# A change to a kernel

A Trainium2 kernel in raw Bass. Each change is traced through the code before it is run; then its result is given, and at the end why.

## The inputs

From the reference program:

~~~python
D_MODEL = 1024
BATCH = 1
SEQ = 512
DEPTH = 1
MOBA_HEADS = 8
MOBA_HEAD_DIM = 64
MOBA_BLOCK = 256
MOBA_TOPK = 3
MOBA_Q_CHUNK = 16
MOBA_WIDTH = MOBA_HEADS * MOBA_HEAD_DIM
DIFF_HEADS = 4
DIFF_HEAD_DIM = 64
DIFF_Q_BLOCK = 128
DIFF_WIDTH = DIFF_HEADS * 2 * DIFF_HEAD_DIM
N_BRANCHES = 2
IN_COLS = 3 * MOBA_WIDTH + 3 * DIFF_WIDTH + N_BRANCHES * D_MODEL
D_FF = -(-8 * D_MODEL // (3 * 256)) * 256
NORM_EPS = 1e-6
SUBLN_EPS = 1e-5
ALIBI_MAX_BIAS = 8.0
NEG = -1e30
CHUNK = 64
N_MEM = 256
MEM_HEADS = 4
MEM_HEAD_DIM = D_MODEL // MEM_HEADS
MIX_WIDTH = D_MODEL
HG_WIDTH = MIX_WIDTH // 2
HG_HEADS = 4
HG_HEAD_DIM = HG_WIDTH // HG_HEADS
SB_WIDTH = MIX_WIDTH - HG_WIDTH
SB_HEADS = 8
SB_HEAD_DIM = SB_WIDTH // SB_HEADS
SB_BLOCK = 128
D_FF_2 = 2816
IN_COLS_2 = 4 * HG_WIDTH + 3 * SB_WIDTH
EPS = 1e-6
_drawn_inputs = setup_inputs
def setup_inputs(seed=0):
    out = dict(first_inputs(seed))
    for name, value in second_inputs(seed + 1).items():
        if name != "x":
            out[name + "_2"] = value
    return out
def setup_inputs(seed=0):
    import zlib
    import numpy as np
    out = dict(_drawn_inputs(seed))
    spreads = {}
    factors = {'lam_q1': 8.0,
     'ffn1_norm_2': 8.0,
     'mix_norm_2': 4.5,
     'hg_gnorm_2': 8.0,
     'sb_gnorm_2': 46.897,
     'mem_q_norm_2': 8.0,
     'mem_kv_norm_2': 8.0,
     'ffn2_norm_2': 25.719}
    for name, (base, spread) in spreads.items():
        noise = np.random.default_rng([zlib.crc32(name.encode()), seed]).standard_normal(out[name].shape)
        drawn = base * np.exp(spread * noise) if base else spread * noise
        out[name] = __import__('jax').numpy.asarray(drawn.astype(out[name].dtype))
    for name, factor in factors.items():
        out[name] = (out[name] * factor).astype(out[name].dtype)
    return out
~~~

## The kernel

This version passes the check below. Parts that the changes do not touch are left out, as marked.

~~~python
import math
from contextlib import ExitStack
import numpy as np
import concourse.bass as bass
from concourse import mybir
F32 = mybir.dt.float32
F32R = mybir.dt.float32r
U32 = mybir.dt.uint32
ALU = mybir.AluOpType
ACT = mybir.ActivationFunctionType
AX = mybir.AxisListType
P = 128
T = 512
D = 1024
KD = D // P
# ... lines 16 to 22 left out
NEG = -1.0e30
EARLY = 3
SUMMED = (1, 2)
EXPLOG = 6
# ... lines 27 to 32 stand in the diff
GAINS = (("norm_mix_pre_g", 8), ("norm_mix_post_g", 8), ("norm_ffn_pre_g", 8), ("norm_ffn_post_g", 8),
         ("ffn1_norm_2", 8), ("mix_norm_2", 8), ("mem_q_norm_2", 8), ("mem_kv_norm_2", 8), ("ffn2_norm_2", 8),
         ("final_norm_2", 8), ("diff_subln_g", 1), ("hg_gnorm_2", 4), ("sb_gnorm_2", 4), ("lb", 8))
# ... lines 36 to 45 left out
class Signals:
    def __init__(self):
        self.handle, self.count, self.value = {}, {}, {}
    def inc(self, name, key=None, by=1):
        n = self.count[name] = self.count.get(name, 0) + by
        if key is not None:
            self.value[name, key] = n
        return self.handle.get(name), by
    def at(self, name, key):
        return self.handle.get(name), self.value.get((name, key), 0)
    def last(self, name):
        return self.handle.get(name), self.count.get(name, 0)
class Gate:
    def __init__(self, engine):
        self.engine, self.passed = engine, {}
    def wait_ge(self, sem, value):
        if sem is not None and self.passed.get(sem.name, 0) < value:
            self.passed[sem.name] = value
            self.engine.wait_ge(sem, value)
class Blank:
    def wait_ge(self, *a, **k):
        return self
# ... lines 68 to 71 left out
class Ring:
    def __init__(self, items):
        self.free = [(i, ()) for i in items]
        self.slot, self.after = {}, {}
    def take(self, key):
        self.slot[key], self.after[key] = self.free.pop(0)
    def give(self, key, *after):
        assert all(i != self.slot[key] for i, _ in self.free)
        self.free.append((self.slot[key], after))
# ... lines 81 to 84 left out
class Plan:
# ... lines 86 to 88 left out
        self.tiles, self.banks = Ring(range(NTILE)), Ring(range(8))
        self.n_dma = self.n_split = 0
        self.held, self.hfree, self.gfree = {}, (), ()
        self.run()
    def step(self, *a):
        self.steps.append(a)
# ... lines 95 to 105 left out
    def mtiles(self, specs, xs, banks, cols=T, ahead=True, before=None):
# ... lines 107 to 117 left out
    def bank(self, key):
        self.banks.take(key)
        return key
    def square(self, acc, c, src, cols, ev):
# ... lines 122 to 129 left out
        done = ("acc_last", acc) if c == KD - 1 else ("acc", (acc, c))
# ... lines 131 to 133 left out
        key = ("n", gen)
# ... lines 135 to 145 left out
    def rstd(self, key, acc, ev, ones, eps, cols=T):
# ... lines 147 to 159 left out
    def end_norm(self, gen, *after):
        self.hfree = (("mm", len(self.weights) - 1),)
        self.tiles.give(("R", ("n", gen)), *after)
    def normed(self, gen, key, bank, mm, scale=1.0, func=None):
# ... lines 164 to 168 left out
    def hgroup(self, gen, ps, before=None):
        banks = [self.bank(("pb", key)) for key, *_ in ps]
# ... lines 171 to 179 left out
    def split_tile(self, src, ev, buf, gen, n):
        self.step("split_tile", src, ev, buf, gen, n, self.gfree if buf == "G" else self.hfree)
    def scores(self, u, i, q, k):
        slope = [DIFF_S[u - 4]] * 2 if u >= 4 else MOBA_S[2 * u:2 * u + 2]
        free = [self.held.get(("L", half), ()) for half in range(2)]
        for half in range(2):
            self.bank(("sc", (u, half), i))
# ... lines 187 to 196 stand in the diff
    def values(self, u, halves, v, bank, evs):
        for j in range(4):
            for h, cols, buf in halves:
                self.step("values", (u, h), j, v, cols, buf, bank, evs[h][j])
    def softmax_unit(self, u, q, k, vr):
        diff = u >= 4
        for half in range(2):
            self.tiles.take(("bias", (u, half)))
        self.scores(u, 3, q, k)
        self.scores(u, 2, q, k)
        for half in range(2):
            self.step("peak", (u, half), half, 0)
        yield
        for half in range(2):
# ... lines 211 to 216 left out
        for half in range(2):
            self.tiles.give(("bias", (u, half)), ("lg", ((u, half), 0)))
        for half in range(2):
            self.step("peak", (u, half), half, 1)
        yield "first"
        for half in range(2):
            self.step("exps", (u, half), half, 1)
        for part in range(2):
# ... lines 225 to 230 left out
        bank = ("ub", u)
# ... lines 232 to 240 left out
            self.tiles.give(v[0], ("vl", (u, 0)))
# ... lines 242 to 260 left out
            self.tiles.give(v[0], ("vl", (u, 1)))
            self.split_tile(bank, ("vl", (u, 1)), "G", 0, u)
# ... lines 263 to 268 left out
    def pipeline(self, units, tail=(), rest=False):
        running = []
        def step():
            for r in sorted(running, key=lambda r: {"first": 0, None: 1, "last": 2}[r[1]]):
                r[1] = next(r[0], running)
            running[:] = [r for r in running if r[1] is not running]
        for projections, stages in units:
            done = []
# ... lines 277 to 287 left out
    def ffn(self, gen, gate, g0, up, u0, down, evac, third0):
        R = None
        for n, (f0, nf) in enumerate(THIRDS):
            G = third0 + n
# ... lines 292 to 328 left out
        free = self.hfree
        for c, (t, ev) in enumerate(outs):
# ... lines 331 to 342 left out
        mm, = self.mtiles([("mem_w_kv_2", 0, KD, c0)], ("M", 0, 0), [b], 256, ahead=ahead)
# ... lines 344 to 346 left out
        for d, (b, mm) in enumerate(made):
# ... lines 348 to 350 left out
        free = self.hfree
        def evac(mt, b, mm, part=0, last=True):
# ... lines 353 to 419 left out
    def first_block(self, turn):
# ... lines 421 to 431 left out
        mem = self.memory_in()
# ... lines 433 to 441 left out
        def unit(u):
            base = 128 * u if u < 4 else 1536 + 128 * (u - 4)
            ps = [(("q", u), "w_in", base, 0.125), (("k", u), "w_in", base + 512), (("vr", u), "w_in", base + 1024)]
            def project(i):
                if u == 0 and i == 2:
                    gate(*early[0])
                    return None
                if u == 0 and i == 0:
                    return self.hgroup(0, ps[0:2], lambda: next(turn, None))
                if u == 0:
                    more_consts()
                    return self.hgroup(0, ps[2:3])
                if u == 4 and i == 2:
                    more_small()
                if (ORDER.index(u), i) in MEM_AT:
                    next(mem, None)
                return self.hgroup(0, [ps[i]])
            return [lambda i=i: project(i) for i in range(3)], lambda done: self.softmax_unit(u, *done)
        self.pipeline([unit(u) for u in ORDER], [lambda g=g: gate(*g) and None for g in early[1:]])
        for _ in mem:
# ... lines 462 to 470 left out
        for mt in range(KD):
# ... lines 472 to 482 left out
            last = mt == KD - 1
# ... lines 484 to 506 left out
        def evac(third, mt, b, mm):
            key = ("o", 2, mt)
            if third == 0:
                self.tiles.take(key)
            self.step("down", key, third, b, mm)
            ev = ("dn", (mt, third))
            self.banks.give(b, ev)
            if third == 2:
                outs.append((key, ev))
# ... lines 516 to 560 stand in the diff
        self.split_tile(("y", key), ("y", key), "G", 7, 4 + u)
        self.tiles.give(("y", key), ("xl", ("G", 7, 4 + u)))
    def prepare(self, u, n, q, f):
        self.tiles.take(("E", u, n))
        self.step("prepare", u, n, q, f)
    def level(self, u, n):
# ... lines 567 to 612 left out
        bank = self.bank(("gub", u))
        mm = ("go", u)
# ... lines 615 to 619 left out
        ev = self.square(("g", u), 0, bank, T, mm)
# ... lines 621 to 626 left out
        self.tiles.give(g, ("og", u))
# ... lines 628 to 630 left out
        free = self.held.get(("L", u % 2), ())
# ... lines 632 to 655 left out
    def second_block(self):
        self.half_ffn(2, "ffn1_w_gu_2", "ffn1_w_down_2", COL["mix_norm_2"], 4)
        self.out_gate = [None] * 4
        self.mem_v = [None] * 4
        made = {}
        def project(key, c0, *how):
            return self.hgroup(3, [(key, "w_in_2", c0, *how)])
        def out_gate(u):
            self.out_gate[u], = project(("og", u), 1536 + u * P, 1.0, "Silu")
        def gated(u):
            c = u * P
            return ([lambda: project(("gq", u), c), lambda: project(("gf", u), 512 + c, 1.0, "Sigmoid"),
# ... lines 668 to 675 stand in the diff
                self.memory_pair(("mv", u), [made[u, 0], made[u, 1]])
                self.mem_v[u] = (("mv", u), ("mp", (("mv", u), 1)))
# ... lines 678 to 685 stand in the diff
                if u < 3 and d == 1:
                    turned(u)
                if u == 3 and d == 0:
                    half(3, 0)
                return self.hgroup(4, [(("mqr", u, d), "mem_w_q_2", u * 256 + d * P, 0.0625)])
            return [lambda d=d: project(d) for d in range(2)], lambda done: self.memory_unit(u, *done)
        step = self.pipeline([memory(u) for u in range(4)], [lambda: half(3, 1)], True)
# ... lines 693 to 725 left out
        for _ in range(EARLY):
# ... lines 727 to 730 left out
class Homes:
    def __init__(self, plan, mem):
        self.plan, self.mem = plan, mem
    def tile(self, key):
        return self.mem["TS"][:, self.plan.tiles.slot[key], :]
    def bank(self, key):
        return self.mem["PS"][self.plan.banks.slot[key]]
# ... lines 738 to 740 left out
        if src in self.plan.tiles.slot:
            return self.tile(src)
        if src in self.plan.banks.slot:
            return self.bank(src)
        return self.bank(src[0])[:, src[1] * 256:(src[1] + 1) * 256]
    def tile_free(self, key):
        return self.plan.tiles.after[key]
    def bank_free(self, key):
        return self.plan.banks.after[key]
# ... lines 750 to 753 left out
def blocks(ap, h):
    return ap.rearrange("p (m h) -> p m h", h=h)
def pieces(j):
    return slice(PO[j], PO[j] + P * (4 - j))
def turned(m, bk, parts):
    n = sum(P * (4 - j) for _, j, _ in parts)
    if parts[0][2] != parts[-1][2]:
        return m["PTB"][:, :, pieces(2)], bk.rearrange("p (a n) -> p a n", a=2)
# ... lines 762 to 772 stand in the diff
    def wait_all(events):
        for ev in events:
            g.wait_ge(*sg.at(*ev))
    def gain0():
        bk = at.bank("gain0")
        g.wait_ge(*sg.at("ident", 0))
        g.wait_ge(*sg.at("d_first", 0))
        e.transpose(bk[:, 0:KD], at.tile("gain0")[0:KD, 0:P], ident[0:KD, 0:KD]).then_inc(*sg.inc("g0", 0))
    def gain1():
# ... lines 782 to 784 left out
        wait_all(at.bank_free("gain1"))
        e.transpose(at.bank("gain1")[:, 0:n], at.tile("small")[0:n, 0:P], ident[0:n, 0:n]).then_inc(*sg.inc("g1", 0))
# ... lines 787 to 789 left out
        bk, f = at.bank(("tx", c)), (c % 2) * P
# ... lines 791 to 798 left out
        bk = at.bank(("mt", c))
# ... lines 800 to 805 left out
    def mm(gid, k):
        n, cnt, xs, banks, cols, kt = plan.groups[gid]
        xh, xl = at.x_hi(xs, k, cols), at.x_lo(xs, k, cols)
        for i in range(cnt):
# ... lines 810 to 820 left out
            last = e.matmul(bk, wh, xl, start=False, stop=k == kt - 1)
# ... lines 822 to 833 left out
        bk = at.bank(("stat", key))
# ... lines 835 to 838 left out
    def turn(src, ev, dst, n):
        bk, t = at.bank(("tb", dst)), at.tile(src)
        g.wait_ge(*sg.at(*ev))
        wait_all(at.bank_free(("tb", dst)))
# ... lines 843 to 845 left out
    def scores(u, i, slope, q, k, free):
# ... lines 847 to 849 left out
        for half in range(2):
            s = slice(64 * half, 64 * half + 64)
# ... lines 852 to 864 stand in the diff
        n = P * (4 - j)
        vt = at.tile(v[0]).rearrange("p (j f) -> p j f", f=P)[:, j, cols]
        if j == 0:
            g.wait_ge(*sg.at(*v[1]))
            wait_all(at.bank_free(bank))
        g.wait_ge(*sg.at(*ev))
# ... lines 871 to 895 stand in the diff
        wait_all(at.bank_free(("lv", u, n)))
        for i in range(4):
            s = slice(i * P, (i + 1) * P)
            right = blocks(E[:, s], 2 * H)[:, :, H:2 * H]
            out = blocks(bk[:, i * 64:(i + 1) * 64], H)
            o = e.matmul(out, E[:, s], right, start=True, stop=True)
        o.then_inc(*sg.inc("lv", (u, n)))
    def diagonal(u, q, f):
        bk, F, Q = at.bank(("dg", u)), at.tile(f[0]), at.tile(q[0])
        g.wait_ge(*sg.at("kk", u))
        g.wait_ge(*sg.at(*q[1]))
        wait_all(at.bank_free(("dg", u)))
# ... lines 908 to 912 left out
        bk, K, V = at.bank(("kv", u)), at.tile(kt[0]), at.tile(v[0])
# ... lines 914 to 921 left out
        bk, V, St, B, At = at.bank(("gub", u)), at.tile(v[0]), at.tile(("St", u)), at.tile(("B", u)), m["AT"][:, u % 2, :]
# ... lines 923 to 933 left out
        bk, kv = at.bank(("ms", u, p)), at.tile(("mk", u))
# ... lines 935 to 944 left out
    def memory_probs(u, j, free):
        bk, L = at.bank(("mj", u, j)), m["L"][u % 2]
# ... lines 947 to 951 left out
    def memory_values(u, d, v):
        bk, V, PT = at.bank(("mo", 2 * u + d)), at.tile(v[0]), m["PT"][u % 2]
        g.wait_ge(*sg.at(*v[1]))
        wait_all(at.bank_free(("mo", 2 * u + d)))
# ... lines 956 to 959 left out
    def finish():
        bk, acc = at.bank("fin"), at.tile(("n", 6))
        g.wait_ge(*sg.at("acc_last", ("n", 6)))
        wait_all(at.bank_free("fin"))
        for j in range(4):
            o = e.matmul(bk[:, j:j + 1], acc[:, j * P:(j + 1) * P], m["onesD"][:, 0:1], start=True, stop=True)
# ... lines 966 to 972 stand in the diff
        if kind in todo:
            todo[kind](*a)
def scalar_program(e, sg, plan, m):
    g, at = Gate(e), Homes(plan, m)
    G, S, X = m["G"], m["SM"], m["X"]
    tables = []
    def wait_all(events):
        for ev in events:
            g.wait_ge(*sg.at(*ev))
# ... lines 982 to 1001 left out
        bk, r = at.bank(("stat", key))[:, 0:cols], at.tile(("R", key))[:, 0:cols]
# ... lines 1003 to 1006 left out
        e.activation(r, bk, ACT.Ln, bias=m["eps"][:, eps:eps + 1], scale=4.0).then_inc(*sg.inc("rs"))
        g.wait_ge(*sg.last("rs"))
        e.activation(r, r, ACT.Exp, scale=-0.5).then_inc(*sg.inc("rs", key))
# ... lines 1010 to 1027 left out
    def memory_hi(c, a):
# ... lines 1029 to 1032 left out
        e.activation(m["MH"][:, n, :], at.bank(("mt", c))[:, a * 256:(a + 1) * 256], ACT.Copy, scale=G[:, g0:g0 + 1]).then_inc(
            *sg.inc("xh", ("M", 0, n)))
    def small_terms():
        explog()
        g.wait_ge(*sg.at("st_a", 0))
        e.activation(S[:, 4:12], S[:, 4:12], ACT.Exp).then_inc(*sg.inc("st_b", 0))
        g.wait_ge(*sg.at("lam", 0))
        e.activation(S[:, 26:28], S[:, 24:26], ACT.Exp).then_inc(*sg.inc("st_b", 1))
    def exps(key, half, part):
        st, L = m["ST"][:, half, :], m["L"][half]
        explog()
        g.wait_ge(*sg.at("ng", (key, part)))
        for i in PARTS[part]:
# ... lines 1046 to 1073 stand in the diff
        wait_all(at.tile_free(("lf", u)))
        e.activation(at.tile(("lf", u)), at.tile(f[0]), ACT.Ln).then_inc(*sg.inc("lf", u))
    def prepare(u, n, q, f):
# ... lines 1077 to 1079 left out
        e.activation(E, E, ACT.Exp).then_inc(*sg.inc("ee", (u, n)))
    def k_decay(u, f):
# ... lines 1082 to 1084 left out
        e.activation(E, E, ACT.Exp).then_inc(*sg.inc("ee", (u, 7)))
    def q_decay(u, q, free):
# ... lines 1087 to 1095 left out
    def memory_scores(u, p, q0, q1, free, tot):
        L, st, bk = m["L"][u % 2], m["ST"][:, u % 2, :], at.bank(("ms", u, p))
# ... lines 1098 to 1100 left out
        for a in range(2):
            i = 2 * p + a
            o = e.activation(L[:, i * 256:(i + 1) * 256], bk[:, a * 256:(a + 1) * 256], ACT.Exp,
                             bias=st[:, 4 + i:5 + i], accum_out=st[:, 8 + i:9 + i])
# ... lines 1105 to 1109 left out
    def finish():
        r, bk = m["ST"][:, 0, 0:4], at.bank("fin")
        explog()
        g.wait_ge(*sg.at("fin", 0))
        e.activation(r, bk[:, 0:4], ACT.Ln, bias=m["eps"][:, 0:1], scale=4.0).then_inc(*sg.inc("fr"))
        g.wait_ge(*sg.last("fr"))
        e.activation(r, r, ACT.Exp, scale=-0.5).then_inc(*sg.inc("fr", 0))
# ... lines 1117 to 1119 left out
    def store(c):
        if c in (1, 4):
            y = at.tile(("ot", c)).rearrange("p (i f) -> p i f", f=P)
            g.wait_ge(*sg.at("fR", 0))
            for j in range(4):
# ... lines 1125 to 1132 stand in the diff
            todo[kind](*a)
def vector_program(e, sg, plan, m):
    g, at = Gate(e), Homes(plan, m)
    G, S, X = m["G"], m["SM"], m["X"]
    def wait_all(events):
        for ev in events:
            g.wait_ge(*sg.at(*ev))
# ... lines 1140 to 1145 left out
    def small_terms():
# ... lines 1147 to 1177 left out
            e.tensor_copy(m["identr"], m["ident"])
            g.wait_ge(*sg.at("upper", 0))
            e.tensor_copy(m["negmask"], m["AT"][:, 0, 0:P]).then_inc(*sg.inc("mask", 0))
# ... lines 1181 to 1199 left out
        bk, R, a = at.bank(("stat", key))[:, 0:cols], at.tile(("R", key))[:, 0:cols], at.tile(("Ra", key))[:, 0:cols]
# ... lines 1201 to 1206 left out
        e.scalar_tensor_tensor(R, a, 3.0, R, ALU.subtract, ALU.mult, reverse0=True).then_inc(*sg.inc("R", key))
# ... lines 1208 to 1216 left out
        e.tensor_tensor(m[buf + "L"][:, n, :], at.view(src), m[buf + "H"][:, n, :].bitcast(F32), ALU.subtract).then_inc(
            *sg.inc("xl", (buf, gen, n)))
# ... lines 1219 to 1235 left out
        for half in range(2):
# ... lines 1237 to 1240 left out
            e.tensor_tensor_reduce(out=m["L"][half][:, rows_of(i)], in0=at.bank(("sc", key, i))[:, 0:n],
                                   in1=at.tile(("bias", key))[:, 384 - i * P:T], scale=1.0, scalar=-3.0e38,
                                   op0=ALU.add, op1=ALU.max, accum_out=m["ST"][:, half, i:i + 1]).then_inc(*sg.inc("lg", (key, i)))
# ... lines 1244 to 1247 left out
    def scaled(key, half, part):
        st, L, c = m["ST"][:, half, :], m["L"][half], PARTS[part][-1]
# ... lines 1250 to 1255 left out
        o.then_inc(*sg.inc("nw", (key, part)))
    def combine(key, half, part):
        st, L, c = m["ST"][:, half, :], m["L"], PARTS[part][-1]
        v = st[:, 12 + c:14 + c]
        g.wait_ge(*sg.at("small", 0))
        g.wait_ge(*sg.at("ex", (key, part)))
        e.reciprocal(v, st[:, 8 + c:10 + c]).then_inc(*sg.inc("rc", (key, part)))
        g.wait_ge(*sg.at("rc", (key, part)))
        e.tensor_scalar(v, v, S[:, 29:30], None, ALU.mult).then_inc(*sg.inc("cs", (key, part)))
        g.wait_ge(*sg.at("cs", (key, part)))
        g.wait_ge(*sg.at("nw", ((key[0], 0), part)))
        for i in PARTS[part]:
# ... lines 1268 to 1274 stand in the diff
            wait_all(free)
            e.tensor_copy(dst, src).then_inc(*sg.inc("ptv", (u, name)))
    def head_norm(key, bank, mm, gcol):
        g.wait_ge(*sg.at("R", key))
        g.wait_ge(*sg.at(*mm))
        wait_all(at.tile_free(("y", key)))
# ... lines 1281 to 1296 left out
    def down(key, third, b, mm):
# ... lines 1298 to 1302 left out
        else:
            g.wait_ge(*sg.at("dn", (mt, third - 1)))
            e.tensor_tensor(t, at.bank(b), t, ALU.add).then_inc(*sg.inc("dn", (mt, third)))
    def post(gen, c, t, ev, gcol):
# ... lines 1307 to 1313 left out
        e.tensor_tensor(X[:, c, :], X[:, c, :], y, ALU.add).then_inc(*sg.inc("x", (gen, c)))
    def add_x(gen, mt, b, mm, scale, before, part):
        g.wait_ge(*sg.at(*mm))
# ... lines 1317 to 1339 stand in the diff
        g.wait_ge(*sg.at("small", 0))
        e.tensor_scalar(F, F, S[:, 20 + u:21 + u], S[:, 16 + u:17 + u], ALU.mult, ALU.add).then_inc(*sg.inc("ff", u))
        g.wait_ge(*sg.at("lf", u))
        e.tensor_scalar(F, F, -1.0, 1.0, ALU.mult, ALU.add).then_inc(*sg.inc("kk", u))
        g.wait_ge(*sg.at("const", 0))
        wait_all(at.tile_free(("B", u)))
        e.tensor_tensor_scan(B, m["reset"], lf, 0.0, ALU.mult, ALU.add).then_inc(*sg.inc("dB", u))
    def prepare(u, n, q, f):
        H = LEVELS[n]
# ... lines 1349 to 1354 left out
    def level(u, n, free):
        H = LEVELS[n]
        mk = blocks(m["masks"][:, n, :].bitcast(U32), 2 * H)[:, :, H:2 * H].unsqueeze(1).to_broadcast([P, 4, P // (2 * H), H])
        dst = m["AT"][:, u % 2, :].rearrange("p (i m h) -> p i m h", i=4, h=2 * H)[:, :, :, H:2 * H]
        src = at.bank(("lv", u, n))[:, 0:256].rearrange("p (i m h) -> p i m h", i=4, h=H)
# ... lines 1360 to 1365 left out
    def k_decay(u, f):
# ... lines 1367 to 1374 left out
    def q_decay(u, q, free):
# ... lines 1376 to 1380 left out
        bk, St, tot = at.bank(("kv", u)), at.tile(("St", u)), m["ST"][:, u % 2, 0:4]
# ... lines 1382 to 1389 left out
    def out_gate(u, gate, gev):
        y = at.tile(("y", ("g", u)))
        g.wait_ge(*sg.at("y", ("g", u)))
        g.wait_ge(*sg.at(*gev))
        e.tensor_tensor(y, y, at.tile(gate), ALU.mult).then_inc(*sg.inc("og", u))
    def memory_scores(u, p, q0, q1, free, tot):
        st, bk = m["ST"][:, u % 2, :], at.bank(("ms", u, p))
# ... lines 1397 to 1401 left out
    def memory_scaled(u):
        L, st = m["L"][u % 2], m["ST"][:, u % 2, :]
# ... lines 1404 to 1415 left out
    def finish_r():
        R, a, bk = m["ST"][:, 0, 0:4], m["ST"][:, 0, 4:8], at.bank("fin")
        g.wait_ge(*sg.at("fr", 0))
        e.scalar_tensor_tensor(a, R, 4.0, R, ALU.mult, ALU.mult).then_inc(*sg.inc("fv"))
        g.wait_ge(*sg.last("fv"))
        e.scalar_tensor_tensor(a, bk[:, 0:4], 1e-6, a, ALU.add, ALU.mult).then_inc(*sg.inc("fv"))
        g.wait_ge(*sg.last("fv"))
        e.scalar_tensor_tensor(R, a, 3.0, R, ALU.subtract, ALU.mult, reverse0=True).then_inc(*sg.inc("fR", 0))
    def store(c):
        if c not in (1, 4, 2, 6):
# ... lines 1426 to 1428 left out
            e.tensor_tensor(y, y, m["ST"][:, 0, 0:4].unsqueeze(2).to_broadcast([P, 4, P]), ALU.mult).then_inc(*sg.inc("ov", c))
    todo = dict(gain0=gain0, gain1=gain1, small_terms=small_terms, consts=consts, split=split, turn_x=turn_x, feed=feed,
# ... lines 1431 to 1437 stand in the diff
        if kind in todo:
            todo[kind](*a)
def pool_program(e, sg, plan, m):
    g, at = Gate(e), Homes(plan, m)
    def wait_all(events):
        for ev in events:
            g.wait_ge(*sg.at(*ev))
    def fill(ap, value):
        e.memset(ap, value).then_inc(*sg.inc("fill"))
        g.wait_ge(*sg.last("fill"))
    def select(ap, op, value, base, pattern, mult):
        return e.affine_select(out=ap, in_=ap, compare_op=op, fill=value, base=base, pattern=pattern, channel_multiplier=mult)
    def first_consts():
        fill(m["ident"], 0.0)
        select(m["ident"], ALU.not_equal, 1.0, 0, [[-1, P]], 1).then_inc(*sg.inc("ident", 0))
        e.memset(m["onesD"], 1.0 / D)
        e.memset(m["eps"][:, 0:1], 4.0e-6)
        e.memset(m["eps"][:, 1:2], 4.0e-5).then_inc(*sg.inc("ones", 0))
    def consts(i):
        if i == 0:
            e.iota(m["Dm"], [[1, T]], base=-384, channel_multiplier=-1, allow_small_or_imprecise_dtypes=True).then_inc(*sg.inc("fill"))
            g.wait_ge(*sg.last("fill"))
# ... lines 1460 to 1477 stand in the diff
            n = i - 3
            H = LEVELS[n]
            mk, nb = m["masks"][:, n, :], P // (2 * H)
            fill(mk, 1.0)
            for pattern, base, mult in (([[-2 * H, nb], [0, 2 * H]], 0, 1), ([[2 * H, nb], [0, 2 * H]], H - 1, -1),
                                        ([[0, nb], [1, 2 * H]], -H, 0)):
                select(blocks(mk, 2 * H), ALU.is_ge, 0.0, base, pattern, mult).then_inc(*sg.inc("fill"))
                g.wait_ge(*sg.last("fill"))
            if i == 9:
                g.wait_ge(*sg.at("mask", 0))
                e.memset(m["AT"][:, 0, :], 0.0)
                e.memset(m["AT"][:, 1, :], 0.0).then_inc(*sg.inc("const", 0))
# ... lines 1490 to 1513 left out
    def prepare(u, n, q, f):
        H = LEVELS[n]
# ... lines 1516 to 1521 left out
    def k_decay(u, f):
# ... lines 1523 to 1532 left out
    todo = dict(first_consts=first_consts, consts=consts, square_add=square_add, scores=scores, merge=merge, gate_r=gate_r,
                prepare=prepare, k_decay=k_decay, store=store)
# ... lines 1535 to 1537 left out
def sync_program(e, sg, plan, m, dram, out):
    g, at = Gate(e), Homes(plan, m)
# ... lines 1540 to 1542 left out
    def wait_all(events):
        for ev in events:
            g.wait_ge(*sg.at(*ev))
    def rows(name):
# ... lines 1547 to 1565 left out
    def weight_dma(n):
        name, k0, kt, c0 = plan.weights[n]
        src = dram[name].rearrange("(c p) n -> p c n", p=P)[:, k0:k0 + kt, c0:c0 + P]
# ... lines 1569 to 1585 left out
def program(nc, dram, out):
    with ExitStack() as ctx:
        def sb(name, shape, dt=F32):
            return ctx.enter_context(nc.sbuf_tensor(name, shape, dt))
        mem = {}
        mem["RAW"] = sb("RAW", [P, NRAW, KD, P])
        mem["WH"] = sb("WH", [P, NSPL, KD, P], F32R)
        mem["WL"] = sb("WL", [P, NSPL, KD, P], F32R)
        for n in ("HH", "HL", "GH", "GL"):
            mem[n] = sb(n, [P, KD, T], F32R)
        for n in ("MH", "ML"):
            mem[n] = sb(n, [P, KD, 256], F32R)
# ... lines 1598 to 1608 stand in the diff
        mem["masks"] = sb("masks", [P, len(LEVELS), P])
        for n in ("Dm", "reset"):
            mem[n] = sb(n, [P, T])[:, :]
        mem["G"] = sb("G", [P, 128])
        mem["eps"] = sb("eps", [P, 2])
        mem["SM"] = sb("SM", [P, 32])
# ... lines 1615 to 1617 left out
        sg = Signals()
# ... lines 1619 to 1624 left out
        sg.handle = {name: ctx.enter_context(nc.semaphore(f"s_{name}")) for name in sg.count}
        sg.count = {}
        block = ctx.enter_context(nc.Block())
        @block.tensor
        def _(eng):
            tensor_program(eng, sg, plan, mem)
        @block.scalar
        def _(eng):
            scalar_program(eng, sg, plan, mem)
        @block.vector
        def _(eng):
            vector_program(eng, sg, plan, mem)
        @block.gpsimd
        def _(eng):
            pool_program(eng, sg, plan, mem)
        @block.sync
        def _(eng):
# ... lines 1642 to 1664 left out
~~~

## The check

Each version is built for the chip and then run in the instruction-level simulator with its race detector on. The run must end, and the outputs must be finite and agree with the reference within bounds. A version can fail by a data race, a semaphore race, a deadlock, NaN or inf, wrong values, a read of memory that it has not written, or a refusal by the build. The simulator fills memory that was never written with NaN and refuses most reads of bytes that still belong to an earlier tile.

## Change 1, to the kernel above

~~~diff
--- before.py
+++ after.py
@@ -27,6 +27,9 @@
 AHEAD = 3
 GROUPS = ((0, 2), (2, 1), (3, 1), (4, 1), (5, 1), (6, 1), (7, 1))
 LO = [0, 128, 384, 768]
+STICK = (((3, 0), (3, 1)), ((2, 0), (2, 1), (1, None)))
+SLO = [0, 512, 128, 768]
+FAR = -2.0 ** 100
 PARTS = ((3, 2), (1, 0))
 PO = [0, 512, 1024, 896]
 LAM_INIT = 0.8 - 0.6 * math.exp(0.0)
@@ -187,10 +190,10 @@
         self.step("scores", u, i, slope, q, k, free)
         for half in range(2):
             self.banks.give(("sc", (u, half), i), ("lg", ((u, half), i)))
-    def turn_probs(self, u, name, parts, ev):
+    def turn_probs(self, u, name, parts, ev, lo=LO):
         bank = self.bank(("tp", u, name))
         free = [e for _, _, PT in parts for e in self.held.get(("PT", PT), ())]
-        self.step("turn_probs", u, name, parts, ev, free)
+        self.step("turn_probs", u, name, parts, ev, free, lo)
         done = ("ptv" if name in "bde" else "pta", (u, name))
         self.banks.give(bank, done)
         return done
@@ -516,45 +519,38 @@
                 state.append(self.square("oacc2", mt, key, T, ev))
         self.ffn(1, "w_gate", 0, "w_up", 0, "w_down", evac, 1)
         self.post_norm(2, outs, "oacc2", state[-1], COL["norm_ffn_post_g"], COL["ffn1_norm_2"], (2, 3))
-    def stick_map(self, u, half, q, k):
-        key = (u, half)
-        free = self.held.get(("PT", half), ())
-        for j in range(4):
-            self.bank(("sk", key, j))
-            self.step("stick_map", key, j, half, q, k, free)
-    def later_sums(self, u, half):
-        self.tiles.take(("S", (u, half)))
-        self.step("later_sums", (u, half), half)
-    def stick_weights(self, u, half):
-        key = (u, half)
-        free = self.held.get(("L", half), ())
-        for j in range(4):
-            self.step("stick_weights", key, j, half, free)
-            self.banks.give(("sk", key, j), ("sw", (key, j)))
-        self.tiles.give(("S", key), ("sm", (key, 3)))
-        self.held["PT", half] = (("sm", (key, 3)),)
+    def stick_part(self, u, part, q, k):
+        free = [self.held.get(("L", half), ()) for half in range(2)]
+        for b in STICK[part]:
+            self.bank(("sk", u, b))
+        self.step("stick_part", u, part, q, k, free)
+        for b in STICK[part]:
+            self.banks.give(("sk", u, b), ("ls", (u, b)))
     def stick_unit(self, u, q, k, vr):
-        self.stick_map(u, 0, q, k)
+        self.stick_part(u, 0, q, k)
         v = self.turn(*vr, ("tv", u), 4)
-        self.later_sums(u, 0)
-        yield
-        self.stick_weights(u, 0)
-        yield
-        self.stick_map(u, 1, q, k)
-        self.tiles.give(q[0], ("sk", ((u, 1), 3)))
-        self.tiles.give(k[0], ("sk", ((u, 1), 3)))
-        self.later_sums(u, 1)
-        yield
-        self.stick_weights(u, 1)
-        yield
-        bank = self.bank(("tub", u))
-        key, mm = ("t", u), ("vl", (("t", u), 1))
-        self.values(key, [(0, slice(0, 64), ("L", 0)), (1, slice(64, P), ("L", 1))], v, bank,
-                    [[("sw", ((u, half), j)) for j in range(4)] for half in range(2)])
-        self.held["L", 0] = self.held["L", 1] = (mm,)
+        yield
+        self.step("stick_exp", u, 0)
+        self.stick_part(u, 1, q, k)
+        self.tiles.give(q[0], ("sk", (u, STICK[1][-1])))
+        self.tiles.give(k[0], ("sk", (u, STICK[1][-1])))
+        yield
+        yield
+        self.step("stick_exp", u, 1)
+        yield
+        key, ev = ("t", u), ("sw", (u, 1))
+        a = self.turn_probs(key, "a", [(0, 0, 0)], ev, SLO)
+        b = self.turn_probs(key, "b", [(0, 1, 0), (0, 3, 0)], ev, SLO)
+        c = self.turn_probs(key, "c", [(1, 0, 1)], ev, SLO)
+        d = self.turn_probs(key, "d", [(1, 1, 1), (1, 3, 1)], ev, SLO)
+        e = self.turn_probs(key, "e", [(0, 2, 0), (1, 2, 1)], ev, SLO)
+        self.held["L", 0] = self.held["L", 1] = (("tp", (key, "e")),)
+        yield
+        bank, mm = self.bank(("tub", u)), ("vl", (key, 1))
+        self.values(key, [(0, slice(0, 64), ("PT", 0)), (1, slice(64, P), ("PT", 1))], v, bank, [[a, b, e, b], [c, d, e, d]])
+        self.held["PT", 0] = self.held["PT", 1] = (mm,)
         self.tiles.give(v[0], mm)
         ev = self.square(key, 0, bank, T, mm)
-        yield
         yield
         self.rstd(key, key, ev, "blk", 0)
         self.head_norm(key, bank, mm, COL["sb_gnorm_2"] + u)
@@ -668,8 +664,8 @@
                      lambda: project(("gi", u), 1024 + c)], lambda done: self.gated_unit(u, *done))
         def stick(u):
             c = u * P
-            return ([lambda: out_gate(u), lambda: project(("tq", u), 2048 + c, 0.125), lambda: project(("tk", u), 2560 + c),
-                     lambda: project(("ti", u), 3072 + c)], lambda done: self.stick_unit(u, *done))
+            return ([lambda: out_gate(u)] * (u < 3) + [lambda: project(("tq", u), 2048 + c, 0.125), lambda: project(("tk", u), 2560 + c),
+                                                       lambda: project(("ti", u), 3072 + c)], lambda done: self.stick_unit(u, *done))
         def half(u, d):
             made[u, d] = self.memory_mtile(D + u * 256 + d * P)
             if d:
@@ -678,8 +674,8 @@
         def turned(u):
             self.mem_v[u] = self.turn(*self.mem_v[u], ("mvt", u), 4)
         step = self.pipeline([f(u) for u in range(4) for f in (gated, stick)],
-                             [lambda u=u, d=d: half(u, d) for u in range(3) for d in range(2)], True)
-        self.end_norm(3, ("pj", ("ti", 3)))
+                             [lambda: out_gate(3)] + [lambda u=u, d=d: half(u, d) for u in range(3) for d in range(2)], True)
+        self.end_norm(3, ("pj", ("og", 3)))
         self.out_proj(4, "w_out_2", 7, COL["mem_q_norm_2"], [step])
         def memory(u):
             def project(d):
@@ -762,11 +758,15 @@
     return m["PT"][parts[0][2]][:, PO[parts[0][1]]:PO[parts[0][1]] + n], bk[:, 0:n]
 def rows_of(i):
     return slice(LO[i], LO[i] + P * (i + 1))
-def later(N, S, j):
-    def at(i, t, n=1):
-        return N[:, PO[i] + (t - i) * P:PO[i] + (t - i + n) * P]
-    return [[(1, at(1, 1), "ns", 1), (2, S[:, P:3 * P], "s2", None)], [(2, at(2, 2), "ns", 2), (3, S[:, 0:P], "s0", None)],
-            [(3, at(3, 3), "ns", 3)], []][j]
+def stick_rows(b):
+    i, half = b
+    return {3: [(half, 3, 0)], 2: [(half, 0, 0), (half, 2, P)], 1: [(0, 1, 0), (1, 1, 256)]}[i]
+def stick_view(m, bk, b, cut):
+    i, half = b
+    if half is None:
+        return m["LB"][:, :, SLO[1]:SLO[1] + 256 - cut], bk.rearrange("p (a n) -> p a n", a=2)[:, :, 0:256 - cut]
+    c = SLO[3] if i == 3 else SLO[0]
+    return m["L"][half][:, c:c + T - cut], bk[:, 0:T - cut]
 def tensor_program(e, sg, plan, m):
     g, at = Gate(e), Homes(plan, m)
     ident = m["ident"]
@@ -852,13 +852,13 @@
             wait_all(at.bank_free(("sc", (u, half), i)))
             e.matmul(at.bank(("sc", (u, half), i))[:, 0:n], at.tile(q[0])[s, i * P:(i + 1) * P], at.tile(k[0])[s, 0:n],
                      start=True, stop=True).then_inc(*sg.inc("sc", ((u, half), i)))
-    def turn_probs(u, name, parts, ev, free):
+    def turn_probs(u, name, parts, ev, free, lo):
         bk, c = at.bank(("tp", u, name)), 0
         g.wait_ge(*sg.at(*ev))
         wait_all(at.bank_free(("tp", u, name)))
         for half, j, _ in parts:
             for i in range(j, 4):
-                o = e.transpose(bk[:, c:c + P], m["L"][half][:, LO[i] + j * P:LO[i] + (j + 1) * P], ident)
+                o = e.transpose(bk[:, c:c + P], m["L"][half][:, lo[i] + j * P:lo[i] + (j + 1) * P], ident)
                 c += P
         o.then_inc(*sg.inc("tp", (u, name)))
     def values(key, j, v, cols, buf, bank, ev):
@@ -871,25 +871,26 @@
         i = e.matmul(at.bank(bank)[cols, j * P:T], vt, m[buf[0]][buf[1]][:, pieces(j)], start=j == 0, stop=j == 3)
         if j == 3:
             i.then_inc(*sg.inc("vl", key))
-    def stick_map(key, j, half, q, k, free):
-        n, s = P * (4 - j), slice(64 * half, 64 * half + 64)
+    def stick_part(u, part, q, k, free):
         g.wait_ge(*sg.at(*q[1]))
         g.wait_ge(*sg.at(*k[1]))
-        wait_all(at.bank_free(("sk", key, j)))
-        e.matmul(at.bank(("sk", key, j))[:, 0:n], at.tile(k[0])[s, j * P:(j + 1) * P], at.tile(q[0])[s, j * P:T],
-                 start=True, stop=True).then_inc(*sg.inc("sk", (key, j)))
-    def stick_weights(key, j, half, free):
-        N, S = m["PT"][half], at.tile(("S", key))
-        bk, n = at.bank(("sk", key, j)), P * (4 - j)
-        g.wait_ge(*sg.at("const", 0))
-        g.wait_ge(*sg.at("ns", (key, j)))
-        e.matmul(bk[:, 0:n], m["negtri"], N[:, pieces(j)], start=False, stop=False, skip_group_check=True)
-        for t, src, name, i in later(N, S, j):
-            c = slice((t - j) * P, (t - j) * P + src.shape[1])
-            g.wait_ge(*sg.at(name, (key, i) if i else key))
-            e.matmul(bk[:, c], m["negones"], src, start=False, stop=False, skip_group_check=True)
+        order = [((3, 0), 0), ((3, 1), 0)] if part == 0 else [((2, 0), 1), ((1, None), 1), ((2, 1), 1), ((1, None), 0), ((2, 0), 0), ((2, 1), 0)]
+        for b, r in order:
+            half, i, c = stick_rows(b)[r]
+            s, n = slice(64 * half, 64 * half + 64), P * (i + 1)
+            wait_all(at.bank_free(("sk", u, b)))
+            e.matmul(at.bank(("sk", u, b))[:, c:c + n], at.tile(q[0])[s, i * P:(i + 1) * P], at.tile(k[0])[s, 0:n], start=True, stop=False,
+                     skip_group_check=True)
         g.wait_ge(*sg.at("mask", 0))
-        e.matmul(bk[:, 0:P], m["identr"], m["negmask"], start=False, stop=True, skip_group_check=True).then_inc(*sg.inc("sm", (key, j)))
+        for b in STICK[part]:
+            ends = [c + P * i for _, i, c in stick_rows(b)]
+            bk, mask = at.bank(("sk", u, b)), m["negmask"]
+            if len(ends) == 2:
+                out = blocks(bk, P)[:, ends[0] // P::(ends[1] - ends[0]) // P, :]
+                mask = mask.unsqueeze(1).to_broadcast([P, 2, P])
+            else:
+                out = bk[:, ends[0]:ends[0] + P]
+            e.matmul(out, m["identr"], mask, start=False, stop=True, skip_group_check=True).then_inc(*sg.inc("sk", (u, b)))
     def level(u, n, free):
         H, E, bk = LEVELS[n], at.tile(("E", u, n)), at.bank(("lv", u, n))
         g.wait_ge(*sg.at("eq", (u, n)))
@@ -966,7 +967,7 @@
         o.then_inc(*sg.inc("fin", 0))
     todo = dict(gain0=gain0, gain1=gain1, turn_x=turn_x, memory_turn=memory_turn, mm=mm, sum_square=sum_square,
                 rstd=rstd, turn=turn, scores=scores,
-                turn_probs=turn_probs, values=values, stick_map=stick_map, stick_weights=stick_weights, level=level,
+                turn_probs=turn_probs, values=values, stick_part=stick_part, level=level,
                 diagonal=diagonal, state=state, gated_out=gated_out, memory_scores=memory_scores, memory_probs=memory_probs,
                 memory_values=memory_values, finish=finish)
     for kind, *a in plan.steps:
@@ -1046,28 +1047,32 @@
             v = L[:, rows_of(i)]
             o = e.activation(v, v, ACT.Exp, bias=st[:, 4 + i:5 + i], accum_out=st[:, 8 + i:9 + i])
         o.then_inc(*sg.inc("ex", (key, part)))
-    def turn_probs(u, name, parts, ev, free):
+    def turn_probs(u, name, parts, ev, free, lo):
         if name not in "bde":
             dst, src = turned(m, at.bank(("tp", u, name)), parts)
             g.wait_ge(*sg.at("tp", (u, name)))
             wait_all(free)
             e.activation(dst, src, ACT.Copy).then_inc(*sg.inc("pta", (u, name)))
-    def stick_map(key, j, half, q, k, free):
-        v, bk = m["PT"][half][:, pieces(j)], at.bank(("sk", key, j))[:, 0:P * (4 - j)]
-        g.wait_ge(*sg.at("sk", (key, j)))
-        wait_all(free)
-        e.activation(v, bk, ACT.Abs).then_inc(*sg.inc("sa"))
+    def stick_part(u, part, q, k, free):
         explog()
-        g.wait_ge(*sg.last("sa"))
-        e.activation(v, v, ACT.Exp, scale=-1.0).then_inc(*sg.inc("sa"))
-        g.wait_ge(*sg.last("sa"))
-        e.activation(v, v, ACT.Ln, bias=1.0).then_inc(*sg.inc("sa", (key, j)))
-    def stick_weights(key, j, half, free):
+        views = [(b,) + stick_view(m, at.bank(("sk", u, b)), b, 1)[:1] for b in STICK[part]]
+        for b in STICK[part]:
+            v, bk = stick_view(m, at.bank(("sk", u, b)), b, 0)
+            g.wait_ge(*sg.at("sk", (u, b)))
+            for events in free:
+                wait_all(events)
+            e.activation(v, bk, ACT.Abs).then_inc(*sg.inc("sa", (u, b)))
+        for b, v in views:
+            g.wait_ge(*sg.at("sa", (u, b)))
+            e.activation(v, v, ACT.Exp, scale=-1.0).then_inc(*sg.inc("se", (u, b)))
+        for b, v in views:
+            g.wait_ge(*sg.at("se", (u, b)))
+            e.activation(v, v, ACT.Ln, bias=1.0).then_inc(*sg.inc("sp", (u, b)))
+    def stick_exp(u, part):
+        v = m["LB"][:, :, 0:SLO[3]] if part else m["LB"][:, :, SLO[3]:SLO[3] + T]
         explog()
-        g.wait_ge(*sg.at("sm", (key, j)))
-        g.wait_ge(*sg.at("ns", (key, j)))
-        wait_all(free)
-        e.activation(m["L"][half][:, pieces(j)], at.bank(("sk", key, j))[:, 0:P * (4 - j)], ACT.Exp).then_inc(*sg.inc("sw", (key, j)))
+        g.wait_ge(*sg.at("ls", (u, STICK[part][-1])))
+        e.activation(v, v, ACT.Exp, scale=-1.0).then_inc(*sg.inc("sw", (u, part)))
     def decay(u, f):
         explog()
         g.wait_ge(*sg.at("ff", u))
@@ -1125,8 +1130,8 @@
                 o = e.activation(y[:, j, :], y[:, j, :], ACT.Copy, scale=m["ST"][:, 0, j:j + 1])
             o.then_inc(*sg.inc("oa", c))
     todo = dict(split=split, feed=feed, square=square, rstd=rstd, normed=normed, plain=plain, turn=turn, split_tile=split_tile,
-                memory_hi=memory_hi, small_terms=small_terms, exps=exps, turn_probs=turn_probs, stick_map=stick_map,
-                stick_weights=stick_weights, decay=decay, prepare=prepare, k_decay=k_decay, q_decay=q_decay,
+                memory_hi=memory_hi, small_terms=small_terms, exps=exps, turn_probs=turn_probs, stick_part=stick_part,
+                stick_exp=stick_exp, decay=decay, prepare=prepare, k_decay=k_decay, q_decay=q_decay,
                 memory_scores=memory_scores, memory_probs=memory_probs, finish=finish, final_gain=final_gain, store=store)
     for kind, *a in plan.steps:
         if kind in todo:
@@ -1268,7 +1273,7 @@
             a, b = L[0][:, rows_of(i)], L[1][:, rows_of(i)]
             o = e.scalar_tensor_tensor(b, b, st[:, 12 + i:13 + i], a, ALU.mult, ALU.add)
         o.then_inc(*sg.inc("cb", (key, part)))
-    def turn_probs(u, name, parts, ev, free):
+    def turn_probs(u, name, parts, ev, free, lo):
         if name in "bde":
             dst, src = turned(m, at.bank(("tp", u, name)), parts)
             g.wait_ge(*sg.at("tp", (u, name)))
@@ -1317,23 +1322,19 @@
         g.wait_ge(*sg.at(*before))
         e.scalar_tensor_tensor(X[:, mt, :], at.bank(b), scale, X[:, mt, :], ALU.mult, ALU.add).then_inc(
             *sg.inc("x", (gen, mt) if part is None else (gen, mt, part)))
-    def stick_map(key, j, half, q, k, free):
-        v, bk = m["PT"][half][:, pieces(j)], at.bank(("sk", key, j))[:, 0:P * (4 - j)]
-        g.wait_ge(*sg.at("sa", (key, j)))
-        e.scalar_tensor_tensor(v, bk, 0.0, v, ALU.max, ALU.add).then_inc(*sg.inc("nb"))
-        g.wait_ge(*sg.last("nb"))
-        g.wait_ge(*sg.at("const", 0))
-        e.tensor_tensor(v[:, 0:P], v[:, 0:P], m["strict"], ALU.mult).then_inc(*sg.inc("ns", (key, j)))
-    def later_sums(key, half):
-        N, s = m["PT"][half], at.tile(("S", key))
-        def part(j, t):
-            return N[:, PO[j] + (t - j) * P:PO[j] + (t - j + 1) * P]
-        wait_all(at.tile_free(("S", key)))
-        g.wait_ge(*sg.at("ns", (key, 3)))
-        e.tensor_tensor(s[:, 0:P], part(2, 3), part(3, 3), ALU.add).then_inc(*sg.inc("s0", key))
-        e.tensor_tensor(s[:, P:2 * P], part(1, 2), part(2, 2), ALU.add)
-        g.wait_ge(*sg.at("s0", key))
-        e.tensor_tensor(s[:, 2 * P:3 * P], part(1, 3), s[:, 0:P], ALU.add).then_inc(*sg.inc("s2", key))
+    def stick_part(u, part, q, k, free):
+        for b in STICK[part]:
+            v, bk = stick_view(m, at.bank(("sk", u, b)), b, 1)
+            g.wait_ge(*sg.at("sp", (u, b)))
+            e.scalar_tensor_tensor(v, bk, 0.0, v, ALU.min, ALU.subtract).then_inc(*sg.inc("sn", (u, b)))
+        for b in STICK[part]:
+            bk, rows = at.bank(("sk", u, b)), stick_rows(b)
+            g.wait_ge(*sg.at("sn", (u, b)))
+            for half, i, c in rows:
+                n, cut = P * (i + 1), (half, i, c) != (b[1], 0, 0)
+                v = m["L"][half][:, SLO[i]:SLO[i] + n - cut][:, ::-1]
+                o = e.tensor_tensor_scan(v, bk[:, c + 1:c + n + 1 - cut][:, ::-1], v, -FAR if cut else 0.0, ALU.add, ALU.subtract)
+            o.then_inc(*sg.inc("ls", (u, b)))
     def decay(u, f):
         F, B, lf = at.tile(f[0]), at.tile(("B", u)), at.tile(("lf", u))
         g.wait_ge(*sg.at(*f[1]))
@@ -1431,7 +1432,7 @@
                 square_last=square_last, rstd=rstd, normed=normed, split_tile=split_tile, memory_lo=memory_lo, memory_r=memory_r,
                 memory_pair=memory_pair, scores=scores, peak=peak, scaled=scaled, combine=combine, turn_probs=turn_probs,
                 head_norm=head_norm, branch=branch, merge_last=merge_last, gate_up=gate_up, down=down, post=post, add_x=add_x,
-                stick_map=stick_map, later_sums=later_sums, decay=decay, prepare=prepare, level=level, k_decay=k_decay,
+                stick_part=stick_part, decay=decay, prepare=prepare, level=level, k_decay=k_decay,
                 diagonal=diagonal, q_decay=q_decay, state=state, out_gate=out_gate, memory_scores=memory_scores,
                 memory_scaled=memory_scaled, final_gain=final_gain, finish_r=finish_r, store=store)
     for kind, *a in plan.steps:
@@ -1460,18 +1461,13 @@
             select(m["Dm"], ALU.is_ge, -1.0e33, 384, [[-1, T]], 1).then_inc(*sg.inc("dm", 0))
         elif i == 1:
             e.memset(m["one128"], 1.0 / 128)
-            e.memset(m["negones"], -1.0)
             fill(m["blk"], 0.0)
             fill(m["blk"][0:64, 0:64], 1.0 / 64)
             fill(m["blk"][64:128, 64:128], 1.0 / 64)
-            fill(m["negtri"], -1.0)
-            select(m["negtri"], ALU.is_ge, 0.0, 0, [[-1, P]], 1)
-            fill(m["strict"], 1.0)
-            select(m["strict"], ALU.is_ge, 0.0, -1, [[1, P]], -1)
         elif i == 2:
             t = m["AT"][:, 0, 0:P]
             fill(t, 0.0)
-            select(t, ALU.is_ge, NEG, -1, [[1, P]], -1).then_inc(*sg.inc("upper", 0))
+            select(t, ALU.is_ge, FAR, -1, [[-1, P]], 1).then_inc(*sg.inc("upper", 0))
             fill(m["reset"], 1.0)
             e.memset(m["reset"].rearrange("p (i t) -> p i t", t=P)[:, :, 0:1], 0.0)
         else:
@@ -1598,11 +1594,12 @@
         mem["RM"] = sb("RM", [P, 256])[:, :]
         mem["X"] = sb("X", [P, KD, T])
         mem["TS"] = sb("TS", [P, NTILE, T])
-        mem["L"] = [sb(f"L{i}", [P, 1280])[:, :] for i in range(2)]
+        mem["LB"] = sb("L", [P, 2, 1280])
+        mem["L"] = [mem["LB"][:, i, :] for i in range(2)]
         mem["PTB"] = sb("PT", [P, 2, 1280])
         mem["PT"] = [mem["PTB"][:, i, :] for i in range(2)]
         mem["AT"] = sb("AT", [P, 2, T])
-        for n in ("ident", "onesD", "one128", "negones", "blk", "negtri", "strict"):
+        for n in ("ident", "onesD", "one128", "blk"):
             mem[n] = sb(n, [P, P])[:, :]
         for n in ("identr", "negmask"):
             mem[n] = sb(n, [P, P], F32R)[:, :]
~~~

### Trace

1. Hunks in order.
   - Constants: STICK, SLO=[0,512,128,768], FAR=-2^100.
   - turn_probs gains `lo`.
   - The plan: stick_part with 2 then 3 banks `("sk", u, b)`, stick_exp, five turns and the values. The S tiles go.
   - out_gate(3) moves to the tail, and end_norm waits `("pj", ("og", 3))`.
   - Helpers stick_rows and stick_view replace later().
   - TensorE: turn_probs uses lo. stick_part does z matmuls plus mask matmuls, inc "sk".
   - ScalarE: Abs/Exp/Ln with sa, se, sp, then stick_exp with sw.
   - VectorE: min/subtract (sn), then a reversed scan (ls).
   - Pool: negones, negtri and strict go. The mask is flipped and filled with FAR.
   - Memory: L becomes one tensor LB [P,2,1280].

2. Space. LB is the two old L tensors joined, and three [P,128] constants disappear. SBUF shrinks.

3. Columns of L. Row 0 sits at 0:128, row 2 at 128:512, row 1 at 512:768 and row 3 at 768:1280. They tile 1280 exactly. stick_view gives 768:1280 for i=3, 0:512 for i=2, and both halves' 512:768 for i=1. All stay in bounds.

4. Mask. `select(t, ALU.is_ge, FAR, -1, [[-1, P]], 1)` keeps 0 where partition - col - 1 >= 0, so keys strictly before the query survive. Queries are now on partitions (`at.tile(q[0])[s, i * P:...]` is stationary), so the direction is right. -2^100 is a power of two and z is absorbed into it.

5. Scan algebra. With v = min(z,0) - ln(1+exp(-|z|)), S_k = z_{k+1} + S_{k+1} - v_k. exp(-S_k) is then sigmoid(z_k) times the later (1-sigmoid) factors.
   - Row 3: L[768:1279] against bk[1:512], 511 each. It starts at 2^100 and meets bk[511]=FAR, giving exactly 0.
   - Row 0: cut is False, so L[0:128] pairs with bk[1:129]. Column 128 belongs to row 2. Does that leak? The first step also subtracts v[127]=-2^100, so the finite foreign value is absorbed.
   - Row 2: L[128:511] against bk[129:512], 383 each. Row 1: 255 each.
   
   The last columns, 511, 767 and 1279, keep Abs = 2^100 and exp gives 0. Nothing becomes inf.

6. ScalarE and VectorE order. Abs waits "sk" and the L readers. Exp waits "sa", Ln waits "se", VectorE waits "sp", the scan waits "sn". stick_exp part 0 waits ls at (3,1), part 1 at (1,None). VectorE is a strict FIFO by the Trainium skill's PSUM page, so the later count covers earlier scans. The scan takes one PSUM and one SBUF tensor, within the one-PSUM-input rule. Banks are released on "ls", after both the Abs read and the scan. Closed.

7. Transposes. Part b for half 0 holds j=1 (384 columns) and j=3 (128), going to PT 512:1024, and PO[3]=896 agrees. Part e goes to 1024:1280 of both halves. values uses [a,b,e,b] and [c,d,e,d], which match. All wait `("sw", (u, 1))`, the later ScalarE exp. L is held until tp "e". Closed.

8. PSUM groups in stick_part, part 0. Bank (3,0) gets one matmul over 0:512 with `start=True`. The mask then has ends=[384] and accumulates on 384:512, where the bits are set. Correct.

9. Part 1, bank (2,0). The order first runs rows[1] = (0,2,128): columns 128:512, `start=True, stop=False`. Two other banks' entries and one row-1 entry follow, then rows[0] = (0,0,0): columns 0:128, again `start=True`. Does the second start disturb row 2? The Trainium skill's PSUM page says a first_mm matmul clears the written bits of the whole 2 KiB bank on every quadrant its output covers, not just its own columns. Both outputs span 128 partitions. After it, bits are set on 0:128 only; the row 2 data remains, with clear bits on 128:512.

10. The mask of that bank: ends = [0, 128+256=384]; `blocks(bk, P)[:, 0::3, :]` picks blocks 0 and 3, with `start=False`. Block 0 has set bits and adds. Block 3 (columns 384:512) has clear bits, so it is overwritten: z + mask becomes mask alone. Row 2's diagonal block holds 0 or FAR, with every unmasked logit replaced by 0. `skip_group_check=True` on both matmuls does not alter the bits.

11. The other banks.
    - (2,1) follows the same order and loses its row 2 diagonal block too.
    - (1,None) gets (1,1,256) first and (0,1,0) later, both with start. The mask goes to blocks 1::2, i.e. 1 and 3. Block 3, half 1's diagonal, is overwritten.
    - No matmul re-establishes the bits in between.
    
    So for every u, the diagonal logits of row block 2 in both heads and of row block 1 in the second head are zero.

12. Is it finite? The overwritten block holds 0 or -2^100, just the values the scan handles in step 5. The unmasked z=0 gives sigmoid 0.5, so weights halve key by key from the diagonal. Earlier blocks then receive nearly no remaining mass for late queries. No NaN arises. The output passes a head norm whose gain sb_gnorm_2 is scaled by 46.897, which makes this branch visible in the result.

13. Row tiles: in bank (1,None), half 1 and half 0 use different row groups. `((2, 1), 1)` stands between them, but no wait does. The Trainium skill says matmuls start and complete in program order, yet it also warns that different row tiles may not access one bank at once. The interposed matmul is from half 1's row tile as well, so half 0's write may begin while it streams into another bank. The first (1,None) write has completed before that one completes, so overlap is limited. This is possible at most.

14. out_gate(3) in the tail: the gated unit's use of it and the "pj" increment stand in lines left out, so nothing is concluded from them.

15. Weighing. Layout, scan, masks and semaphores hold. The second `start=True` in each shared bank followed by an accumulating mask is certain on every schedule. It turns three diagonal blocks per unit into bare masks. The row-tile overlap is only possible. The forecast is a run that ends, with finite outputs that differ from the reference.

Verdict before the run: it gives wrong values (chance of passing: 28 in 100).

### Result

The version failed with a data race.

~~~text
PsumBankConflict: PSUM bank conflict (core 0): PE WRITE(ps7) and the earlier PE WRITE(ps7) both use PSUM bank 7, partitions 0-31, and nothing orders them: the earlier instruction is PE instruction #5284 and engine PE is only synchronized with PE instructions through #5243. PSUM collision: two Tensor Engine matmuls from different row tiles (stationary operands at SBUF partitions 64 and 0, tiling mode 64x128) write the same PSUM bank quadrant (partitions 0-127 and 0-127) without ordering. The PE array runs different row tiles of one tiling mode concurrently; on trn2 this is NRT error 1004 (PSUM_COLLISION) at 4 or more fp32 columns per matmul and silently wrong sums at 1-2 columns.
Prior Instruction I-6369 :  PE Matmult wait:S[s_ls]>=2 out=[dt.float32@ps7_set+256:[[512, 128], [1, 256]]] in=[dt.float32@TS_set+756224:[[11776, 64], [1, 256]], dt.float32@TS_set+759424:[[11776, 64], [1, 128]]] start_tensor_calc=True stop_tensor_calc=False tile_size=(64, 128) tile_position=(64, 0) 
Current Instruction I-6371 :  PE Matmult out=[dt.float32@ps7_set:[[512, 128], [1, 256]]] in=[dt.float32@TS_set+2560:[[11776, 64], [1, 256]], dt.float32@TS_set+5760:[[11776, 64], [1, 128]]] start_tensor_calc=True stop_tensor_calc=False tile_size=(64, 128) tile_position=(0, 0) 
~~~

## Trying a fix

Step 13: in ps7, bank (1,None), I-6369 writes column 256 up from row tile 64, I-6371 column 0 up from row tile 0; PE is synchronized only through #5243. The repair needs a completion wait between them, and one start per bank for steps 9 to 11.

~~~diff
--- before.py
+++ after.py
@@ -880,6 +880,10 @@
             s, n = slice(64 * half, 64 * half + 64), P * (i + 1)
             wait_all(at.bank_free(("sk", u, b)))
-            e.matmul(at.bank(("sk", u, b))[:, c:c + n], at.tile(q[0])[s, i * P:(i + 1) * P], at.tile(k[0])[s, 0:n], start=True, stop=False,
-                     skip_group_check=True)
+            if b[1] is None and r == 0:
+                g.wait_ge(*sg.at("sk", (u, "row")))
+            o = e.matmul(at.bank(("sk", u, b))[:, c:c + n], at.tile(q[0])[s, i * P:(i + 1) * P], at.tile(k[0])[s, 0:n],
+                         start=r == len(stick_rows(b)) - 1, stop=False, skip_group_check=True)
+            if b[1] is None and r == 1:
+                o.then_inc(*sg.inc("sk", (u, "row")))
         g.wait_ge(*sg.at("mask", 0))
         for b in STICK[part]:
~~~

The half 0 write now waits for the half 1 write of bank (1,None) to complete. The increment precedes the wait on the same queue, so no deadlock arises, and later "sk" counts shift for every reader alike. One start per bank clears the bits once; the second row block overwrites clear columns and both masks add. Only a fault in left-out lines or in later, unreached instructions remains as a risk, so a pass is likely. Chance of passing: 85 in 100.

The patched version passed the check.

The run confirms that both edits together pass; neither was tested alone, and the patched version was not run on a chip. The wait on `("sk", (u, "row"))` cures the collision, because it orders the half 1 write before the half 0 write of bank `(1, None)`. It gives up any overlap between that earlier write and the last three z matmuls. The single start per bank keeps the bits that the masks need. No other printed place needs mending.

## Why change 1 failed

The rule that decides the case is in the Trainium skill's PSUM page: two TensorE writes from different row tiles of one tiling mode may not reach one bank and quadrant unsynchronized. Disjoint columns do not help. Before the change each `("sk", key, j)` bank took its 64-row z matmul from one half only.

A second fault lay behind the first, by the rule on written bits: a later `start=True` clears the whole bank's bits, so an accumulating mask overwrites the first group's logits. The failing run stopped before it could show this. Before the change each such bank had one start.

The page measured error 1004 for such pairs at 4 or more columns, and here there are 256, so harm on a chip is likely. The exact overlap behind the interposed matmul was not run.

The trace in hindsight. Step 13 found the pair and quoted the rule, then discounted it because `((2, 1), 1)` stood between, and called it "possible at most". Program-order start and completion was taken to limit the overlap, but it does not synchronize different row tiles. The checker needs an ordering edge, and the loop over `order` contains no wait on the earlier matmul. Step 15 then ranked this below the flags fault. Its statement that the semaphores hold is false, because this wait is missing, and so is its forecast of a run that ends with finite outputs.

Steps 9 to 11 follow the page's written-bits rule. The failing run ended before any value was compared, so it neither confirmed nor refuted them. The patched version removes that fault through `start=r == len(stick_rows(b)) - 1`.

To carry over. When matmuls from different row tiles of one tiling mode, here the two partition halves, write the same quadrant of one PSUM bank, require a wait or an explicit drain between the row tiles or a bank per row tile; an unrelated matmul between them is no ordering. Also check that a second `start=True` in the same bank and quadrant is not followed by an accumulation onto the first group's columns.
